# A change to a kernel

A Trainium2 kernel in raw Bass. Each change is traced through the code before it is run; then its result is given, and at the end why.

## The inputs

From the reference program:

~~~python
D_MODEL = 1024
BATCH = 1
SEQ = 256
DEPTH = 1
CHUNK = 64
N_MEM = 256
HEAD_DIM = 64
D_MIX = D_MODEL
FOX_HEADS = D_MIX // 2 // HEAD_DIM
CHK_HEADS = D_MIX // 2 // HEAD_DIM
D_FOX = FOX_HEADS * HEAD_DIM
D_CHK = CHK_HEADS * HEAD_DIM
LEFT_CHUNKS = 8
BAND = (LEFT_CHUNKS + 1) * CHUNK
MAX_REL = 128
N_REL = 2 * MAX_REL + 1
Q_BLOCK = 128
MEM_HEADS = 4
MEM_HEAD_DIM = D_MODEL // MEM_HEADS
D_FF = 4 * D_MODEL
EPS = 1e-6
D_IN = 3 * D_FOX + FOX_HEADS + 3 * D_CHK
GDN_HEAD_K = 128
GDN_HEAD_V = 128
GDN_HEADS = D_MODEL // GDN_HEAD_V
GDN_CONV = 4
GDN_CHUNK = 64
GDN_QK_DIM = GDN_HEADS * GDN_HEAD_K
GDN_V_DIM = GDN_HEADS * GDN_HEAD_V
GDN_CONV_DIM = 2 * GDN_QK_DIM + GDN_V_DIM
ATT_HEAD_DIM = 128
ATT_HEADS = D_MODEL // ATT_HEAD_DIM
ATT_KV_HEADS = 2
ATT_Q_DIM = ATT_HEADS * ATT_HEAD_DIM
ATT_KV_DIM = ATT_KV_HEADS * ATT_HEAD_DIM
IDX_HEADS = 8
IDX_DIM = 64
TOPK_MAX = 256
ROPE_THETA = 500000.0
ROPE_FRACTION = 4
D_FF_2 = 4 * D_MODEL
_drawn_inputs = setup_inputs
def setup_inputs(seed=0):
    out = dict(first_inputs(seed))
    for name, value in second_inputs(seed + 1).items():
        if name != "x":
            out[name + "_2"] = value
    return out
def setup_inputs(seed=0):
    import zlib
    import numpy as np
    out = dict(_drawn_inputs(seed))
    spreads = {}
    factors = {'norm_mix_g_2': 6.238,
     'gdn_norm_g_2': 8.0,
     'q_norm_g_2': 23.12,
     'k_norm_g_2': 22.991,
     'norm_mlp_g_2': 15.334}
    for name, (base, spread) in spreads.items():
        noise = np.random.default_rng([zlib.crc32(name.encode()), seed]).standard_normal(out[name].shape)
        drawn = base * np.exp(spread * noise) if base else spread * noise
        out[name] = __import__('jax').numpy.asarray(drawn.astype(out[name].dtype))
    for name, factor in factors.items():
        out[name] = (out[name] * factor).astype(out[name].dtype)
    return out
~~~

## The kernel

This version passes the check below. Parts that the changes do not touch are left out, as marked.

~~~python
from contextlib import ExitStack
import numpy as np
import concourse.bass as bass
from concourse import mybir
F32 = mybir.dt.float32
F32R = mybir.dt.float32r
ALU = mybir.AluOpType
ACT = mybir.ActivationFunctionType
AX_X = mybir.AxisListType.X
P = 128
S = 256
NT = S // P
D = 1024
KC = D // P
EPS = 1e-6
# ... lines 16 to 22 left out
GH, GD = 8, 128
AH, AKV, AD = 8, 2, 128
IH, ID = 8, 64
TOPK = 64
ROPE_THETA = 500000.0
AR, IR = AD // 8, ID // 8
RAW_SLOTS = 4
SPLIT_SLOTS = 3
AHEAD = SPLIT_SLOTS - 1
C_ID, C_CAUSAL, C_ZERO, C_SEL, C_DMASK = 0, 128, 384, 640, 648
C_LEVEL = C_DMASK + P
LEVELS = 7
C_COS = C_LEVEL + LEVELS * P
C_SIN = C_COS + NT * AR
C_ICOS = C_SIN + NT * AR
C_ISIN = C_ICOS + NT * IR
N_CONST = C_ISIN + NT * IR
O_FQ, O_FK, O_FV, O_F, O_CQ, O_CK, O_CV = 0, 512, 1024, 1536, 1544, 2056, 2568
O_QKV, O_Z, O_GAB, O_AQ, O_AKV, O_IQ, O_IKW, O_GA, O_GB = 0, 3072, 4096, 4112, 5136, 5648, 6160, 6232, 7256
# ... lines 42 to 52 left out
    for cc, cs, half in ((C_COS, C_SIN, AR), (C_ICOS, C_ISIN, IR)):
# ... lines 54 to 61 left out
    return np.ascontiguousarray(np.transpose(rel_bias[0][:, idx], (1, 0, 2)))
V_GAIN, V_NARROW = 0, 8 * KC
# ... lines 64 to 70 stand in the diff
    def rows(wgt, c0, n):
        return wgt[0][:, c0:c0 + n].reshape(KC, P, n).transpose(1, 0, 2)
    gains = [a["g_mem_kv"], a["g_mix_pre"], np.concatenate([a["g_fox_out"], a["g_chk_out"]], 1), a["g_mem_pre"],
             a["g_ff_pre"], a["norm_mix_g_2"], a["norm_mlp_g_2"], a["norm_mlp_g_2"]]
    narrow = np.concatenate([rows(a["w_in"], O_F, 8), rows(a["w_in_2"], O_GAB, 16), rows(a["w_in_2"], O_IKW, 72)], 2)
# ... lines 76 to 82 stand in the diff
        return w[name][0, k0 * P:(k0 + kc) * P, c0:c0 + n].rearrange("(c p) n -> p c n", p=P)
    def group(tag, form, name, c0, ncol, kchunks=KC):
        ids = []
        if form == "B":
            for c in range(c0, c0 + ncol, 256):
                ids.append(len(units))
                units.append(dict(form="B", src=rows(name, c, 256, 0, KC), banks=[None]))
        else:
            for c in range(c0, c0 + ncol, 512):
                for k in range(0, kchunks, 4):
                    ids.append(len(units))
                    units.append(dict(form="A", src=rows(name, c, 512, k, 4), k0=k, first=k == 0,
                                      last=k == kchunks - 4, banks=[None, None]))
        of[tag] = of.get(tag, []) + ids
# ... lines 97 to 107 left out
    group("mo", "A", "w_mo", 0, D)
    group("ff1", "A", "w_ff1", 0, 512)
    group("ff1", "B", "w_ff1", 512, FF - 512)
    group("ff2", "A", "w_ff2", 0, D, FF // P)
# ... lines 112 to 119 stand in the diff
    group("up", "A", "w_mlp_up_2", 0, 512)
    group("up", "B", "w_mlp_up_2", 512, FF - 512)
    group("down", "A", "w_mlp_down_2", 0, D, FF // P)
    bank, uses = 0, [0] * 4
# ... lines 124 to 138 left out
    def wait(self, eng, sem, k=1):
# ... lines 140 to 142 left out
def build_program(nc, w, consts, small, rel, out):
    units, of = weight_units(w)
    NU = len(units)
    ctx = ExitStack()
    with ctx:
        def sb(name, shape, dt=F32, at=ctx):
            return at.enter_context(nc.sbuf_tensor("s_" + name, shape, dt))
        def sem(name):
            return ctx.enter_context(nc.semaphore(name))
# ... lines 152 to 159 left out
        xn = sb("xn", [P, NT, D])
        cst = sb("cst", [P, N_CONST])
        sm = sb("sm", [P, N_SMALL])
        gcol = sm[:, V_GAIN:V_NARROW].rearrange("p (j c) -> p j c", c=KC)
# ... lines 164 to 169 stand in the diff
        ws_lo = sb("ws_lo", [P, KC, 96], F32R, at=n0)
        n0.close()
# ... lines 172 to 174 left out
        nmax = sb("nmax", [P, 56])
        rsum = sb("rsum", [P, 56])
        rinv = sb("rinv", [P, 56])
        half = sb("half", [P, 32])
# ... lines 179 to 189 left out
        conv_h = sb("conv_h", [P, 24, 4])
        hsum = sb("hsum", [P, 80])
        hrms = sb("hrms", [P, 80])
# ... lines 193 to 213 left out
        hid_v = sb("hid_v", [P, 2, 512], at=r2)
# ... lines 215 to 223 stand in the diff
        score = sb("score", [P, NT, S], at=b0)
        work = junk[:].rearrange("p (t s) -> p t s", t=NT)
# ... lines 226 to 249 stand in the diff
        b2.close()
        b3 = ExitStack()
        sb("under_APT", [P, NT * GH * 2 * P], at=b3)
        vnew = sb("vnew", [P, GH, GD], at=b3)
# ... lines 254 to 266 left out
        acc = [ctx.enter_context(nc.psum_tensor(f"acc{i}", [P, 512], F32)) for i in range(4)]
        aux = [ctx.enter_context(nc.psum_tensor(f"aux{i}", [P, 512], F32)) for i in range(4)]
# ... lines 269 to 281 left out
        sc_done, l_done, p_done, pt_done, ptc_done, pv_done, rinv_done, y_done = [sem(n) for n in (
            "sc_done", "l_done", "p_done", "pt_done", "ptc_done", "pv_done", "rinv_done", "y_done")]
# ... lines 284 to 288 left out
        g2_in, g2_a, g2_g, g2_tr, g2_ct, g2_sel, g2_tm, g2_eg = [sem("g2_" + n) for n in ("in", "a", "g", "tr", "ct", "sel", "tm", "eg")]
        set2_done, ik_done, rope_i, iqT_mm, iqT_copied = [sem(n) for n in (
            "set2_done", "ik_done", "rope_i", "iqT_mm", "iqT_copied")]
        idx_mm, idx_relu, idx_acc, aqk_ss, aqk_rms, aqk_scaled, aqk_done, aT_mm, aT_copied = [sem(n) for n in (
            "idx_mm", "idx_relu", "idx_acc", "aqk_ss", "aqk_rms", "aqk_scaled", "aqk_done", "aT_mm", "aT_copied")]
        conv_done, conv2_done, tanh_done, qkv_done = [sem(n) for n in ("conv_done", "conv2_done", "tanh_done", "qkv_done")]
        gate_tanh, tok_mm, tok_copied, tok_sq, tok_ss, tok_rms, tok_done = [sem(n) for n in (
            "gate_tanh", "tok_mm", "tok_copied", "tok_sq", "tok_ss", "tok_rms", "tok_done")]
# ... lines 297 to 306 left out
        GAIN = {"mem": 0, "mix": 1, "y": 2, "mpre": 3, "memo": None, "ff": 4, "mix2": 5, "merged": None, "mlp2": 6}
# ... lines 308 to 516 left out
        def nt_pe(pe, n, src, banks=range(4)):
# ... lines 518 to 534 left out
        def nt_dve(dve, n, hi, lo, banks=range(4)):
# ... lines 536 to 575 left out
        def y_act(act, t, g):
            N.wait(act, nt_tr)
            for c in range(4):
                k = 4 * g + c
                act.activation(h_hi[:, k, t * P:(t + 1) * P], Y_BANK[t][g][:, c * P:(c + 1) * P], ACT.Copy,
                               scale=gcol[:, GAIN["y"], k:k + 1]).then_inc(nt_hi, 1)
        def y_dve(dve, t, g):
            N.wait(dve, nt_hi, 4)
            for c in range(4):
                k, ts = 4 * g + c, slice(t * P, (t + 1) * P)
                dve.scalar_tensor_tensor(h_lo[:, k, ts], Y_BANK[t][g][:, c * P:(c + 1) * P], gcol[:, GAIN["y"], k:k + 1],
                                         h_hi[:, k, ts].bitcast(F32), ALU.mult, ALU.subtract).then_inc(nt_lo, 1)
        def evac_b(act, u, dst, scale=1.0):
            act.wait_ge(unit_done, u + 1)
            act.activation(dst, acc[units[u]["banks"][0]][:], ACT.Copy, scale=scale).then_inc(acc_free[units[u]["banks"][0]], 1)
        def evac_a(act, u, dsts, scale=1.0):
# ... lines 592 to 595 left out
        def bufs(i):
            return bufs1 if i < I_DSA else bufs2
        S_BANK, PT_BANK, V_BANK = (aux[0], aux[3]), aux[1], aux[2]
        def at_pe_scores(pe, i, it):
            if i >= 2:
                pe.wait_ge(l_done, i - 1)
            nk = it["nk"]
# ... lines 603 to 606 left out
        def at_dve_mask(dve, i, it):
            dve.wait_ge(sc_done, i + 1)
# ... lines 609 to 614 stand in the diff
            act.wait_ge(l_done, i + 1)
# ... lines 616 to 622 stand in the diff
            if i:
                pe.wait_ge(ptc_done, i)
            nb = it["nk"] // P
# ... lines 626 to 629 left out
        def at_dve_copy(dve, i, it):
# ... lines 631 to 634 left out
            dve.tensor_copy(bufs(i)[2][:, :, 0:nb, :], PT_BANK[:, 0:2 * nb * P].rearrange("p (j b s) -> p j b s", j=2, b=nb)).then_inc(ptc_done, 2)
            dve.reciprocal(rinv[:, i:i + 2], rsum[:, i:i + 2]).then_inc(rinv_done, 2)
        def at_pe_pv(pe, i, its):
# ... lines 638 to 640 left out
            for j, it in enumerate(its):
                nb, dv = it["nk"] // P, it["dv"]
# ... lines 643 to 645 left out
        def at_act_out(act, i, it):
            act.wait_ge(pv_done, i // 2 * 2 + 2)
            act.wait_ge(rinv_done, i // 2 * 2 + 2)
            dv = it["dv"]
# ... lines 650 to 680 left out
        def mem_items():
            items = []
            for t in range(NT):
                for h in range(MH):
                    ts = slice(t * P, (t + 1) * P)
                    items.append(dict(nk=S, scale=1.0, dv=MD,
                                      qk=[(mqT[:, 2 * h + c, ts], mkT[:, 2 * h + c, :]) for c in range(2)],
                                      bias=cst[:, C_ZERO:C_ZERO + S],
# ... lines 689 to 694 left out
        def dsa_items():
            items = []
            for t in range(NT):
# ... lines 698 to 705 stand in the diff
        DSA = dsa_items()
# ... lines 707 to 883 left out
        def advance_hi(act, u, q=None):
            if u + AHEAD < NU:
                unit_hi(act, u + AHEAD, q)
        def advance_lo(dve, u, q=None):
            if u + AHEAD < NU:
                unit_lo(dve, u + AHEAD, q)
        EVAC_B = {"fq": (fqT, 0.125), "fk": (fkT, 1.0), "cq": (cqT, 0.125), "ck": (ckT, 1.0), "mk": (mkT, 1.0), "mq": (mqT, 0.0625)}
# ... lines 891 to 972 left out
        def both(ap, n=NT):
            return ap.unsqueeze(1).broadcast_to([ap.shape[0], n] + list(ap.shape[1:]))
        g16 = [gate8[:, j, :].rearrange("p (t h) -> p t h", t=NT) for j in range(8)]
        BETA, EG, A_EXP = g16[7], g16[5], gate8[:, 3, 0:8]
# ... lines 977 to 999 left out
        def gates2_dve_sum(dve):
            dve.wait_ge(g2_tr, 1)
            for t in range(NT):
                ts = slice(t * P, (t + 1) * P)
                dve.tensor_tensor_scan(cum[:, ts], sel_a[0:8, ts], aux[3][0:8, ts], 0.0, ALU.mult, ALU.add)
            dve.drain()
            dve.tensor_copy(sel_r[0:8, :], cum[:]).then_inc(g2_ct, 1)
            dve.tensor_scalar(sel_a[32:40, :], cum[:], -1.0, None, ALU.mult).then_inc(g2_ct, 1)
        def gates2_pool(pool):
            pool.wait_ge(g2_ct, 2)
            pool.tensor_tensor(sel_l[0:40], both(sel_a[0:40, :], 8),
                               cst[0:40, C_SEL:C_SEL + 8].unsqueeze(2).broadcast_to([40, 8, S]), ALU.mult).then_inc(g2_sel, 1)
        def gates2_pe_tm(pe):
            pe.wait_ge(g2_ct, 2)
            for t in range(NT):
                i = pe.transpose(aux[3][:, t * 8:(t + 1) * 8], cum[:, t * P:(t + 1) * P], cst[0:8, C_ID:C_ID + 8])
            i.then_inc(g2_tm, 1)
# ... lines 1017 to 1033 stand in the diff
            for t in range(NT):
                c = t * 88 + 16
                act.activation(iqk[:, t, IH:IH + 2, :], both(aux[1][:, c:c + ID]), ACT.Copy).then_inc(ik_done, 1)
                act.activation(iw[:, t, :], aux[1][:, c + ID:c + ID + IH], ACT.Copy, scale=float(IH * ID) ** -0.5).then_inc(ik_done, 1)
        def idx_rope_dve(dve):
            wait_copied(dve, "iq")
            dve.wait_ge(ik_done, 2 * NT)
# ... lines 1041 to 1047 stand in the diff
            pe.wait_ge(g2_a, 4)
            pe.wait_ge(ik_done, 2 * NT)
            for j in range(IH // 2 + 1):
# ... lines 1051 to 1055 left out
        def idx_tr_act(act):
            for b in range(3):
                act.wait_ge(iqT_mm, b + 1)
                n = 2 if b < 2 else 1
                act.activation(iqkT[:, 2 * b:2 * b + n, :], aux[b][:, 0:n * S], ACT.Copy).then_inc(iqT_copied, 1)
        def idx_scores(eng, which, between):
            for j in range(NT * IH):
                t, h = j // IH, j % IH
                nk = (t + 1) * P
# ... lines 1065 to 1078 left out
                else:
# ... lines 1080 to 1083 left out
                    else:
                        dve.wait_ge(idx_acc, j)
                        dve.scalar_tensor_tensor(score[:, t, 0:nk], relu_i[:, h % 2, 0:nk], iw[:, t, h:h + 1], score[:, t, 0:nk],
                                                 ALU.mult, ALU.add).then_inc(idx_acc, 1)
                between(j)
        def topk_dve(dve, tick):
            sc, wk, sl = [[v[:, t, 0:(t + 1) * P] for t in range(NT)] for v in (score, work, selb)]
            dve.wait_ge(idx_acc, IH * NT)
            for t in range(NT):
                nk = (t + 1) * P
                dve.tensor_tensor(sc[t], sc[t], cst[:, C_CAUSAL + 2 * P - nk:C_CAUSAL + 2 * P], ALU.add)
            for r in range(TOPK // 8):
                src = sc if r == 0 else wk
                dve.drain()
                for t in range(NT):
                    dve.max(top8[:, t], src[t])
# ... lines 1100 to 1107 stand in the diff
            dve.drain()
# ... lines 1109 to 1123 stand in the diff
                wait_copied(act, "aq")
                act.wait_ge(idx_acc, NT * IH)
            for h in range(AH + AKV):
                i = t * (AH + AKV) + h
                if i >= 4:
# ... lines 1129 to 1148 stand in the diff
                    pe.wait_ge(aT_copied, 1)
                for hh in range(2):
                    for t in range(NT):
                        i = pe.transpose(aux[j % 4][:, hh * S + t * P:hh * S + (t + 1) * P], aqk[:, t, 2 * j + hh, :], ident())
                i.then_inc(aT_mm, 1)
        def aqk_act(act):
# ... lines 1155 to 1161 stand in the diff
            act.wait_ge(set2_done, 1)
            if j >= 2:
                act.wait_ge(conv_done, j - 1)
                act.wait_ge(conv2_done, j - 1)
            b = units[u]["banks"][0]
            act.activation(cin[:, j % 2, 3:3 + S], acc[b][:, 0:S], ACT.Copy)
            c = 2 * j + 1
            for tap in (3, 2, 1, 0):
                dst = qkvT[:, c, :] if tap == 3 else cprod[:, j % 2, tap, :]
                i = act.activation(dst, acc[b][:, S:2 * S], ACT.Copy, scale=conv_h[:, c, tap:tap + 1])
            i.then_inc(acc_free[b], 1)
        def conv_pool(pool, j):
            wait_read(pool, of["qkv"][j])
            c = 2 * j + 1
            for tap in (2, 1, 0):
                d = 3 - tap
                if d > 1:
                    pool.drain()
                i = pool.tensor_tensor(qkvT[:, c, d:S], qkvT[:, c, d:S], cprod[:, j % 2, tap, 0:S - d], ALU.add)
            i.then_inc(conv_done, 1)
        def conv_dve(dve, j):
            wait_read(dve, of["qkv"][j])
            c = 2 * j
            for tap in range(4):
                tw, src, dst = conv_h[:, c, tap:tap + 1], cin[:, j % 2, tap:tap + S], qkvT[:, c, :]
                if tap == 0:
                    i = dve.tensor_scalar(dst, src, tw, None, ALU.mult)
                else:
                    dve.drain()
                    i = dve.scalar_tensor_tensor(dst, src, tw, dst, ALU.mult, ALU.add)
            i.then_inc(conv2_done, 1)
        def qkv_act_tanh(act, j):
            act.wait_ge(conv_done, j + 1)
            act.wait_ge(conv2_done, j + 1)
            if j >= 2:
                act.wait_ge(qkv_done, j - 1)
            act.activation(tanh_c[:, j % 2, :], qkvT[:, 2 * j:2 * j + 2, :].rearrange("p m s -> p (m s)"), ACT.Tanh).then_inc(tanh_done, 1)
        def qkv_dve(dve, j):
            dve.wait_ge(tanh_done, j + 1)
            v = qkvT[:, 2 * j:2 * j + 2, :].rearrange("p m s -> p (m s)")
            dve.scalar_tensor_tensor(v, tanh_c[:, j % 2, :], 1.0, v, ALU.add, ALU.mult).then_inc(qkv_done, 1)
        def gate_act(act, tag, j):
            u = of[tag][j]
            act.wait_ge(unit_done, u + 1)
# ... lines 1206 to 1214 stand in the diff
            cs = slice(g * 512, (g + 1) * 512)
            base = {"z": 0, "ga": 4, "gb": 8}[tag] + 2 * g
            for t in range(NT):
                n, b = base + t, units[u]["banks"][t]
# ... lines 1219 to 1225 stand in the diff
                    i = dve.scalar_tensor_tensor(xn[:, t, cs], th, 1.0, xn[:, t, cs], ALU.add, ALU.mult)
                i.then_inc(acc_free[b], 1)
# ... lines 1228 to 1230 left out
        TOK = [(kind, n, g) for kind in (1, 0, 2) for n in range(NT) for g in range(2)]
        squares = kdec[:].rearrange("p (j h) d -> p j (h d)", j=2)
        def tok_pe(pe, b):
            kind, n, g = TOK[b]
            pe.wait_ge(qkv_done, {1: 8, 0: 8, 2: 12}[kind])
            if b >= 4:
                pe.wait_ge(tok_copied, b - 3)
# ... lines 1238 to 1240 left out
        def tok_act(act, b):
            kind, n, g = TOK[b]
            act.wait_ge(tok_mm, b + 1)
            if kind < 2:
                if b >= 2:
                    act.wait_ge(tok_ss, b - 1)
                act.activation(squares[:, b % 2, :], aux[b % 4][:], ACT.Square).then_inc(tok_sq, 1)
            dst = {1: khat, 0: qh, 2: vb}[kind][:, n, 4 * g:4 * g + 4, :]
            act.activation(dst, aux[b % 4][:].rearrange("p (h d) -> p h d", h=4), ACT.Copy).then_inc(tok_copied, 1)
        def tok_dve(dve, b):
            kind, n, g = TOK[b]
            if kind < 2:
# ... lines 1253 to 1284 stand in the diff
            for hh in range(4):
                i = pe.transpose(aux[b % 4][:, hh * P:(hh + 1) * P], src[:, n, 4 * g + hh, :], ident())
            i.then_inc(back_mm, 1)
        def back_act(act, b):
            kind, n, g = BACK[b]
            act.wait_ge(back_mm, b + 1)
            dst = khT[:, n, 4 * g:4 * g + 4, :] if kind == 0 else kbqT[:, n, kind - 1, 4 * g:4 * g + 4, :]
            act.activation(dst, aux[b % 4][:].rearrange("p (h s) -> p h s", h=4), ACT.Copy).then_inc(back_copied, 1)
        def dt_pe(pe, b):
# ... lines 1294 to 1297 left out
            for hh in range(4):
                ts = slice(n * P, (n + 1) * P)
# ... lines 1300 to 1476 left out
        def merge_act(act, n, g):
# ... lines 1478 to 1483 left out
            for hh in range(4):
                c = 52 + 8 * n + 4 * g + hh
                act.activation(junk[:, hh * P:(hh + 1) * P], vb[:, n, 4 * g + hh, :], ACT.Square,
                               accum_out=hsum[:, c:c + 1]).then_inc(o_ss, 1)
# ... lines 1488 to 1493 left out
        def merge_dve(dve, n, g):
# ... lines 1495 to 1502 left out
            dve.scalar_tensor_tensor(xn[:, n, cs], xn[:, n, cs], 0.5, vb[:, n, 4 * g:4 * g + 4, :].rearrange("p h d -> p (h d)"),
                                     ALU.mult, ALU.add).then_inc(merged_done, 1)
        def plain_add(dve, tag, g, tiles=range(NT)):
            for t in tiles:
                wait_piece(dve, tag, g, t)
                b, cs = units[half_unit(tag, g)]["banks"][t], slice(g * 512, (g + 1) * 512)
                if tag == "down":
                    dve.wait_ge(r2_done, NT + t + 1)
                    dve.scalar_tensor_tensor(x[:, t, cs], acc[b][:], r2_col("mlp2", t), x[:, t, cs], ALU.mult, ALU.add).then_inc(acc_free[b], 1)
                else:
                    dve.tensor_tensor(x[:, t, cs], x[:, t, cs], acc[b][:], ALU.add).then_inc(acc_free[b], 1)
        def wait_added(eng, tag, g, t):
            b, n = released(of[tag][(g + 1) * len(of[tag]) // 2 - 1])[t]
# ... lines 1516 to 1524 stand in the diff
            xr = w["x"][0].rearrange("(t p) d -> p t d", p=P)
            for t in range(NT):
                sp.dma_start(x[:, t, :], xr[:, t, :]).then_inc(x_in, 16)
            sp.dma_start(cst[:, 0:P], consts[:, 0:P]).then_inc(id_in, 16)
            sp.dma_start(sm[:, 0:V_NARROW], small[:, 0:V_NARROW]).then_inc(gain_in, 16)
            gpos = {of["fk"][0]: ("g_mix_post", 0), of["mo"][0]: ("g_mem_post", 4), of["ff2"][0]: ("g_ff_post", 8)}
            for u in range(NU):
                if u == 2:
                    sp.dma_start(sm[:, V_NARROW:], small[:, V_NARROW:]).then_inc(small_in, 16)
                    sp.dma_start(cst[:, P:], consts[:, P:]).then_inc(cst_in, 16)
# ... lines 1535 to 1545 left out
                dst = w_raw[u % RAW_SLOTS][:].rearrange("p (c n) -> p c n", c=units[u]["src"].shape[1])
# ... lines 1547 to 1554 left out
        def _(pool):
# ... lines 1556 to 1574 left out
            gates2_pool(pool)
# ... lines 1576 to 1584 stand in the diff
            merge_pool(pool, 1, 1)
# ... lines 1586 to 1588 left out
        def _(act):
# ... lines 1590 to 1673 left out
            def between(j):
                if j % 2:
# ... lines 1676 to 1717 stand in the diff
                    gate_tick(7 + b // 4)
# ... lines 1719 to 1767 left out
        def _(dve):
# ... lines 1769 to 1836 left out
            ff_dve(dve, "mo", "p_mo", "ff", 2)
# ... lines 1838 to 1844 stand in the diff
            advance_lo(dve, of["iq"][0])
            gates2_dve_in(dve)
            advance_lo(dve, of["iq"][1])
# ... lines 1848 to 1852 left out
            def between(j):
                if j % 2 == 0 and j or j == NT * IH - 1:
# ... lines 1855 to 1897 stand in the diff
                dt_dve(dve, b)
# ... lines 1899 to 1954 left out
        def _(pe):
# ... lines 1956 to 1959 left out
            def mm(tag, *js, hi=h_hi, lo=h_lo, fresh=False, parts=range(4)):
                for j in js or range(len(of[tag])):
                    first = fresh and j < (2 if units[of[tag][j]]["form"] == "A" else 1)
                    unit_mm(pe, of[tag][j], hi, lo, normed[0] - KC if first else None, parts)
# ... lines 1964 to 2071 left out
            mm("aq", 1)
            gates2_pe_tm(pe)
            def between(j):
# ... lines 2075 to 2082 stand in the diff
                for j, q in dsa_parts(i):
                    mm("qkv", j, parts=[q])
            attention_pe(pe, DSA, I_DSA, between)
# ... lines 2086 to 2094 stand in the diff
                    mm("ga", 3)
                if b == 7:
                    mm("gb", 0)
# ... lines 2098 to 2165 left out
~~~

## The check

Each version is built for the chip and then run in the instruction-level simulator with its race detector on. The run must end, and the outputs must be finite and agree with the reference within bounds. A version can fail by a data race, a semaphore race, a deadlock, NaN or inf, wrong values, a read of memory that it has not written, or a refusal by the build. The simulator fills memory that was never written with NaN and refuses most reads of bytes that still belong to an earlier tile.

## Change 1, to the kernel above

~~~diff
--- before.py
+++ after.py
@@ -64,7 +64,8 @@
 V_BC8 = V_NARROW + KC * 96
 V_HEAD = V_BC8 + 24
 V_CONV = V_HEAD + 3 * P
-N_SMALL = V_CONV + 24 * 4
+V_HCOL = V_CONV + 24 * 4
+N_SMALL = V_HCOL + 2
 def small_inputs(a):
     def chunks(g):
         return g.reshape(-1, P).T
@@ -76,7 +77,7 @@
     vectors = [a["b_fgt"], a["a_log_2"], a["dt_bias_2"], a["q_norm_g_2"], a["k_norm_g_2"], a["gdn_norm_g_2"]]
     return np.ascontiguousarray(np.concatenate(
         [chunks(g) for g in gains] + [narrow.reshape(P, -1)] + [np.repeat(v, P, 0) for v in vectors]
-        + [a["conv_w_2"][0].reshape(4, 24, P).transpose(2, 1, 0).reshape(P, -1)], 1))
+        + [a["conv_w_2"][0].reshape(4, 24, P).transpose(2, 1, 0).reshape(P, -1), a["q_norm_g_2"].T, a["k_norm_g_2"].T], 1))
 def weight_units(w):
     units, of = [], {}
     def rows(name, c0, n, k0, kc):
@@ -112,8 +113,10 @@
     group("akv", "A", "w_in_2", O_AKV, 512)
     group("iq", "A", "w_in_2", O_IQ, 512)
     group("aq", "A", "w_in_2", O_AQ, 1024)
-    group("qkv", "B", "w_in_2", O_QKV, 3 * D)
-    group("z", "A", "w_in_2", O_Z, D)
+    for g in range(2):
+        group("qkv", "B", "w_in_2", O_QKV + g * 512, 512)
+        group("z", "A", "w_in_2", O_Z + g * 512, 512)
+    group("qkv", "B", "w_in_2", O_QKV + D, 2 * D)
     group("ga", "A", "w_in_2", O_GA, D)
     group("gb", "A", "w_in_2", O_GB, D)
     group("out2", "A", "w_out_2", 0, D)
@@ -164,6 +167,7 @@
         ws_raw = sm[:, V_NARROW:V_BC8].rearrange("p (c n) -> p c n", c=KC)
         bc8 = sm[:, V_BC8:V_HEAD].rearrange("p (j h) -> p j h", h=8)
         ghead = sm[:, V_HEAD:V_CONV].rearrange("p (j d) -> p j d", d=P)
+        hcol = sm[:, V_HCOL:V_HCOL + 2]
         gpost = sb("gpost", [P, D])
         n0 = ExitStack()
         ws_hi = sb("ws_hi", [P, KC, 96], F32R, at=n0)
@@ -215,9 +219,14 @@
         r2.close()
         a0 = ExitStack()
         qkvT = sb("qkvT", [P, 24, S], at=a0)
+        i0 = ExitStack()
+        iqk = sb("iqk", [P, NT, IH + 2, ID], at=i0)
+        iqkT = sb("iqkT", [P, IH // 2 + 1, S], at=i0)
+        i0.close()
+        zg = sb("zg", [P, NT, D], at=a0)
         b0 = ExitStack()
+        aqT = sb("aqT", [P, AH, S], at=b0)
         bufs2 = softmax_buffers(b0, "2")
-        aqT = sb("aqT", [P, AH, S], at=b0)
         akT = sb("akT", [P, AKV, S], at=b0)
         av = sb("av", [P, NT, AKV * AD], at=b0)
         selb = sb("selb", [P, NT, S], at=b0)
@@ -226,24 +235,25 @@
         top8 = sb("top8", [P, NT, 8], at=b0)
         relu_i = sb("relu_i", [P, 2, S], at=b0)
         aqk = sb("aqk", [P, NT, AH + AKV, AD], at=b0)
-        iqk = sb("iqk", [P, NT, IH + 2, ID], at=b0)
         iw = sb("iw", [P, NT, IH], at=b0)
-        iqkT = sb("iqkT", [P, IH // 2 + 1, S], at=b0)
         rope_t = sb("rope_t", [P, 4, (AH + AKV) * AR], at=b0)
-        cin = sb("cin", [P, 2, 3 + S], at=b0)
-        tanh_c = sb("tanh_c", [P, 2, 512], at=b0)
+        rope_g = sb("rope_g", [P, 2, 4, NT, AR], at=b0)
         b0.close()
         b1 = ExitStack()
         khat = sb("khat", [P, NT, GH, GD], at=b1)
         kb = sb("kb", [P, NT, GH, GD], at=b1)
         qh = sb("qh", [P, NT, GH, GD], at=b1)
         vb = sb("vb", [P, NT, GH, GD], at=b1)
+        kdec = sb("kdec", [P, GH, GD], at=b1)
+        tanh_g = sb("tanh_g", [P, 2, 512], at=b1)
         Um1 = sb("Um1", [P, 2, 4, P], at=b1)
-        kdec = sb("kdec", [P, GH, GD], at=b1)
-        zg = sb("zg", [P, NT, D], at=b1)
-        tanh_g = sb("tanh_g", [P, 2, 512], at=b1)
         sqb = sb("sqb", [P, 2, 512], at=b1)
         b1.close()
+        c1 = ExitStack()
+        sb("under_conv", [P, 4 * NT * D + GH * GD + 2 * 512], at=c1)
+        cin = sb("cin", [P, 2, 3 + S], at=c1)
+        tanh_c = sb("tanh_c", [P, 2, 512], at=c1)
+        c1.close()
         b2 = ExitStack()
         APT = sb("APT", [P, NT, GH, 2, P], at=b2)
         DT = sb("DT", [P, NT, GH, P], at=b2)
@@ -609,6 +619,12 @@
             if i >= 2:
                 dve.wait_ge(p_done, i - 1)
             nk = it["nk"]
+            if "row" in it:
+                dve.tensor_tensor_reduce(out=bufs(i)[0][:, i % 2, 0:nk], in0=S_BANK[i % 2][:, 0:nk], in1=it["bias"], scale=1.0,
+                                         scalar=-3e38, op0=ALU.add, op1=ALU.max, accum_out=nmax[:, i:i + 1])
+                dve.drain()
+                dve.scalar_tensor_tensor(nmax[:, i:i + 1], nmax[:, i:i + 1], -1.0, it["row"], ALU.mult, ALU.mult).then_inc(l_done, 1)
+                return
             dve.tensor_tensor_reduce(out=bufs(i)[0][:, i % 2, 0:nk], in0=S_BANK[i % 2][:, 0:nk], in1=it["bias"], scale=-it["scale"],
                                      scalar=3e38, op0=ALU.add, op1=ALU.min, accum_out=nmax[:, i:i + 1]).then_inc(l_done, 1)
         def at_act_exp(act, i, it):
@@ -616,7 +632,7 @@
             if i >= 3:
                 act.wait_ge(pt_done, i - 2)
             nk = it["nk"]
-            act.activation(bufs(i)[1][:, i % 3, 0:nk], bufs(i)[0][:, i % 2, 0:nk], ACT.Exp, bias=nmax[:, i:i + 1], scale=-1.0,
+            act.activation(bufs(i)[1][:, i % 3, 0:nk], bufs(i)[0][:, i % 2, 0:nk], ACT.Exp, bias=nmax[:, i:i + 1], scale=it.get("row", -1.0),
                            accum_out=rsum[:, i:i + 1]).then_inc(p_done, 1)
         def at_pe_tr(pe, i, it):
             pe.wait_ge(p_done, i + 2)
@@ -698,8 +714,8 @@
                 for h in range(AH):
                     kv = h // (AH // AKV)
                     ts, nk = slice(t * P, (t + 1) * P), (t + 1) * P
-                    items.append(dict(nk=nk, scale=float(AD) ** -0.5, dv=AD, qk=[(aqT[:, h, ts], akT[:, kv, 0:nk])],
-                                      bias=selb[:, t, 0:nk],
+                    items.append(dict(nk=nk, dv=AD, qk=[(aqT[:, h, ts], akT[:, kv, 0:nk])],
+                                      bias=selb[:, t, 0:nk], row=hrms[:, (AH + AKV) * t + h:(AH + AKV) * t + h + 1],
                                       v=[av[:, b, kv * AD:(kv + 1) * AD] for b in range(t + 1)],
                                       out=xn[:, t, h * AD:(h + 1) * AD]))
             return items
@@ -1017,17 +1033,24 @@
         def gates2_act_eg(act):
             act.wait_ge(g2_tm, 1)
             act.activation(gate8[:, 5, :], aux[3][:, 0:16], ACT.Exp).then_inc(g2_eg, 1)
-        def rope(dve, v, heads, n, c_cos, c_sin, t):
-            cos, sin = [cst[:, c + t * n:c + (t + 1) * n].unsqueeze(1).broadcast_to([P, heads, n]) for c in (c_cos, c_sin)]
+        def rope(dve, v, t, parts):
+            n = parts[0][2][0].shape[-1]
+            heads = parts[-1][1]
             tmp = [rope_t[:, j, 0:heads * n].rearrange("p (h d) -> p h d", h=heads) for j in range(4)]
-            x1, x2 = v[:, :, 0:n], v[:, :, n:2 * n]
-            dve.tensor_tensor(tmp[0], x1, cos, ALU.mult)
-            dve.tensor_tensor(tmp[1], x2, sin, ALU.mult)
-            dve.tensor_tensor(tmp[2], x2, cos, ALU.mult)
-            dve.tensor_tensor(tmp[3], x1, sin, ALU.mult)
+            for j, o in enumerate((0, n, n, 0)):
+                for a, b, tables in parts:
+                    dve.tensor_tensor(tmp[j][:, a:b], v[:, a:b, o:o + n], tables[j].unsqueeze(1).broadcast_to([P, b - a, n]), ALU.mult)
             dve.drain()
-            dve.tensor_tensor(x1, tmp[0], tmp[1], ALU.subtract)
-            return dve.tensor_tensor(x2, tmp[2], tmp[3], ALU.add)
+            dve.tensor_tensor(v[:, :, 0:n], tmp[0], tmp[1], ALU.subtract)
+            return dve.tensor_tensor(v[:, :, n:2 * n], tmp[2], tmp[3], ALU.add)
+        def table(c, n, t):
+            return cst[:, c + t * n:c + (t + 1) * n]
+        def rope_gain_dve(dve):
+            for k in range(2):
+                for j, (c, o) in enumerate(((C_COS, 0), (C_SIN, AR), (C_COS, AR), (C_SIN, 0))):
+                    dve.tensor_tensor(rope_g[:, k, j], cst[:, c:c + NT * AR].rearrange("p (t n) -> p t n", t=NT),
+                                      both(ghead[:, k, o:o + AR]), ALU.mult)
+            dve.memset(hcol[0:2 * AR, :], 1.0)
         def ik_act(act):
             act.wait_ge(narrow_done, 2)
             act.wait_ge(g2_in, 1)
@@ -1041,7 +1064,8 @@
             for t in range(NT):
                 if t:
                     dve.wait_ge(rope_i, t)
-                rope(dve, iqk[:, t], IH + 2, IR, C_ICOS, C_ISIN, t).then_inc(rope_i, 1)
+                cos, sin = table(C_ICOS, IR, t), table(C_ISIN, IR, t)
+                rope(dve, iqk[:, t], t, [(0, IH + 2, (cos, sin, cos, sin))]).then_inc(rope_i, 1)
         def idx_tr_pe(pe):
             pe.wait_ge(rope_i, NT)
             pe.wait_ge(g2_in, 1)
@@ -1100,8 +1124,7 @@
                 dve.drain()
                 for t in range(NT):
                     dve.match_replace(wk[t], top8[:, t], src[t], NEG)
-                if r % 2:
-                    tick()
+                tick(r)
             dve.drain()
             for t in range(NT):
                 dve.tensor_tensor(wk[t], wk[t], sc[t], ALU.is_equal)
@@ -1109,15 +1132,13 @@
             for t in range(NT):
                 dve.tensor_scalar(sl[t], wk[t], NEG, None, ALU.mult)
             dve.drain()
-        def aqk_dve(dve, tick):
-            for t in range(NT):
-                dve.wait_ge(aqk_scaled, 10 * (t + 1))
-                dve.tensor_tensor(aqk[:, t, 0:AH], aqk[:, t, 0:AH], both(ghead[:, 0, :], AH), ALU.mult)
-                dve.tensor_tensor(aqk[:, t, AH:], aqk[:, t, AH:], both(ghead[:, 1, :], AKV), ALU.mult)
-                dve.drain()
-                rope(dve, aqk[:, t], AH + AKV, AR, C_COS, C_SIN, t).then_inc(aqk_done, 1)
-                dve.drain()
-                tick()
+        def aqk_dve(dve):
+            dve.wait_ge(aqk_ss, NT * (AH + AKV))
+            for t in range(NT):
+                if t:
+                    dve.drain()
+                rope(dve, aqk[:, t], t, [(0, AH, [rope_g[:, 0, j, t] for j in range(4)]),
+                                         (AH, AH + AKV, [rope_g[:, 1, j, t] for j in range(4)])]).then_inc(aqk_done, 1)
         def aqk_act_squares(act, t):
             if t == 0:
                 wait_copied(act, "akv")
@@ -1129,20 +1150,25 @@
                     act.wait_ge(aqk_ss, i - 3)
                 act.activation(relu_i[:, i // 2 % 2, (i % 2) * P:(i % 2 + 1) * P], aqk[:, t, h, :], ACT.Square,
                                accum_out=hsum[:, i:i + 1]).then_inc(aqk_ss, 1)
-        def aqk_act_scale(act, t):
+        def aqk_act_scale(act):
             act.wait_ge(aqk_rms, 1)
-            for h in range(AH + AKV):
-                c = 10 * t + h
-                act.activation(aqk[:, t, h, :], aqk[:, t, h, :], ACT.Copy, scale=hrms[:, c:c + 1]).then_inc(aqk_scaled, 1)
+            act.wait_ge(aqk_done, NT)
+            for t in range(NT):
+                for h in range(AH, AH + AKV):
+                    c = (AH + AKV) * t + h
+                    act.activation(aqk[:, t, h, :], aqk[:, t, h, :], ACT.Copy, scale=hrms[:, c:c + 1]).then_inc(aqk_scaled, 1)
         def aqk_pool(pool):
             pool.wait_ge(aqk_ss, NT * (AH + AKV))
-            pool.tensor_scalar(hsum[:, 0:20], hsum[:, 0:20], 1.0 / AD, EPS, ALU.mult, ALU.add)
+            v = hsum[:, 0:NT * (AH + AKV)].rearrange("p (t h) -> p t h", t=NT)
+            pool.tensor_scalar(v[:, :, 0:AH], v[:, :, 0:AH], AD * EPS, None, ALU.add)
+            pool.tensor_scalar(v[:, :, AH:], v[:, :, AH:], 1.0 / AD, EPS, ALU.mult, ALU.add)
             pool.drain()
             pool.tensor_tensor(hrms[:, 0:20], hsum[:, 0:20], half[:, 0:20], ALU.pow).then_inc(aqk_rms, 1)
-        def aqk_pe(pe, tick):
+        def aqk_pe(pe):
             for j in range(5):
                 if j == 0:
                     pe.wait_ge(aqk_done, NT)
+                    pe.wait_ge(aqk_scaled, NT * AKV)
                     pe.wait_ge(idx_relu, NT * IH)
                     pe.wait_ge(g2_eg, 1)
                 if j == 4:
@@ -1155,7 +1181,7 @@
             for j in range(5):
                 act.wait_ge(aT_mm, j + 1)
                 dst = aqT[:, 2 * j:2 * j + 2, :] if j < 4 else akT[:, 0:2, :]
-                act.activation(dst, aux[j % 4][:], ACT.Copy).then_inc(aT_copied, 1)
+                act.activation(dst, aux[j % 4][:], ACT.Copy, scale=hcol[:, j // 4:j // 4 + 1]).then_inc(aT_copied, 1)
         def qkv_act_in(act, j):
             u = of["qkv"][j]
             act.wait_ge(unit_done, u + 1)
@@ -1206,9 +1232,10 @@
             base = {"z": 0, "ga": 4, "gb": 8}[tag] + (j // 2) * 2
             for t in range(NT):
                 n = base + t
-                if n >= 2:
+                if tag == "gb" or j > 1 and tag == "ga":
                     wait_read(act, u - 2)
-                act.activation(tanh_g[:, n % 2, :], acc[units[u]["banks"][t]][:], ACT.Tanh, scale=0.5).then_inc(gate_tanh, 1)
+                cs = slice((j // 2) * 512, (j // 2 + 1) * 512)
+                act.activation(zg[:, t, cs] if tag == "z" else tanh_g[:, n % 2, :], acc[units[u]["banks"][t]][:], ACT.Tanh, scale=0.5).then_inc(gate_tanh, 1)
         def gate_dve(dve, tag, j):
             u = of[tag][j]
             g = j // 2
@@ -1219,7 +1246,7 @@
                 dve.wait_ge(gate_tanh, n + 1)
                 th = tanh_g[:, n % 2, :]
                 if tag == "z":
-                    i = dve.scalar_tensor_tensor(zg[:, t, cs], th, 1.0, acc[b][:], ALU.add, ALU.mult)
+                    i = dve.scalar_tensor_tensor(zg[:, t, cs], zg[:, t, cs], 1.0, acc[b][:], ALU.add, ALU.mult)
                 elif tag == "ga":
                     i = dve.scalar_tensor_tensor(zg[:, t, cs], th, 1.0, zg[:, t, cs], ALU.add, ALU.mult)
                 else:
@@ -1253,32 +1280,40 @@
                 dve.wait_ge(tok_sq, b + 1)
                 c = 20 + (0 if kind == 1 else 16) + 8 * n + 4 * g
                 dve.tensor_reduce(hsum[:, c:c + 4], squares[:, b % 2, :].rearrange("p (h d) -> p h d", d=GD), AX_X, ALU.add).then_inc(tok_ss, 1)
-        def tok_rms_pool(pool):
-            pool.wait_ge(tok_ss, 8)
-            pool.tensor_scalar(hsum[:, 20:52], hsum[:, 20:52], EPS, None, ALU.add)
+        def tok_rms_pool(pool, kind):
+            pool.wait_ge(tok_ss, 8 - 4 * kind)
+            c = 36 - 16 * kind
+            if kind:
+                pool.tensor_scalar(hsum[:, c:c + 16], hsum[:, c:c + 16], EPS, None, ALU.add)
+            else:
+                pool.tensor_scalar(hsum[:, c:c + 16], hsum[:, c:c + 16], EPS, float(GD), ALU.add, ALU.mult)
             pool.drain()
-            pool.tensor_tensor(hrms[:, 20:52], hsum[:, 20:52], half[:], ALU.pow)
-            pool.drain()
-            pool.tensor_scalar(hrms[:, 36:52], hrms[:, 36:52], float(GD) ** -0.5, None, ALU.mult).then_inc(tok_rms, 1)
+            pool.tensor_tensor(hrms[:, c:c + 16], hsum[:, c:c + 16], half[:, 0:16], ALU.pow).then_inc(tok_rms, 1)
         def per_head(ap):
             return ap.unsqueeze(2).broadcast_to([P, GH, GD])
-        def tok_scale_dve(dve, tick):
-            dve.wait_ge(tok_rms, 1)
-            dve.wait_ge(tok_copied, 12)
-            dve.wait_ge(g2_eg, 1)
-            for n in range(NT):
+        def tok_scale_dve(dve, k):
+            n = k % 2
+            if k == 0:
+                dve.wait_ge(tok_rms, 1)
+                dve.wait_ge(tok_copied, 8)
+                dve.wait_ge(g2_eg, 1)
+            if k < 2:
                 dve.tensor_tensor(khat[:, n], khat[:, n], per_head(hrms[:, 20 + 8 * n:28 + 8 * n]), ALU.mult).then_inc(tok_done, 1)
+            elif k < 4:
+                dve.wait_ge(tok_done, n + 1)
+                dve.tensor_tensor(kb[:, n], khat[:, n], per_head(BETA[:, n, :]), ALU.mult).then_inc(tok_done, 1)
+            elif k < 6:
+                dve.wait_ge(tok_rms, 2)
                 dve.tensor_tensor(qh[:, n], qh[:, n], per_head(hrms[:, 36 + 8 * n:44 + 8 * n]), ALU.mult).then_inc(tok_done, 1)
-                dve.wait_ge(tok_done, 4 * n + 1)
-                dve.tensor_tensor(kb[:, n], khat[:, n], per_head(BETA[:, n, :]), ALU.mult).then_inc(tok_done, 1)
-                tick()
+            else:
+                dve.wait_ge(tok_copied, 12)
                 dve.tensor_tensor(vb[:, n], vb[:, n], per_head(BETA[:, n, :]), ALU.mult).then_inc(tok_done, 1)
-                if n == 0:
-                    tick()
         BACK = [(kind, n, g) for kind in range(3) for n in range(NT) for g in range(2)]
         def back_pe(pe, b):
             kind, n, g = BACK[b]
-            pe.wait_ge(tok_done, 4 * n + (1, 3, 2)[kind])
+            pe.wait_ge(tok_done, 2 * kind + n + 1)
+            if b < 4:
+                pe.wait_ge(tok_copied, 9 + b)
             if b >= 4:
                 pe.wait_ge(back_copied, b - 3)
             src = (khat, kb, qh)[kind]
@@ -1516,9 +1551,10 @@
             eng.wait_ge(acc_free[b], n)
         GATES = [("z", j) for j in range(4)] + [("ga", j) for j in range(4)] + [("gb", j) for j in range(4)]
         def gate_pair(q):
-            return GATES[q - 1] if q >= 2 and q % 2 == 0 else None
+            return GATES[q - 1] if q >= 6 and q % 2 == 0 else None
+        TOPK_UNITS = [("qkv", 0), ("qkv", 1), ("z", 0), ("z", 1), ("qkv", 2), ("qkv", 3), ("z", 2), ("z", 3)]
         def dsa_parts(i):
-            return [(6 + q // 4, q % 4) for q in range(3 * i, 3 * i + 3) if q < 6 * 4]
+            return [(4 + q // 4, q % 4) for q in range(3 * i, 3 * i + 3) if q < 6 * 4]
         block = ctx.enter_context(nc.Block())
         @block.sync
         def _(sp):
@@ -1576,9 +1612,12 @@
             conv_pool(pool, 0)
             conv_pool(pool, 1)
             aqk_pool(pool)
-            for j in range(2, 12):
+            for j in range(2, 10):
                 conv_pool(pool, j)
-            tok_rms_pool(pool)
+            tok_rms_pool(pool, 1)
+            conv_pool(pool, 10)
+            conv_pool(pool, 11)
+            tok_rms_pool(pool, 0)
             inv_pool(pool, 0, lambda l: None)
             inv_pool(pool, 1, lambda l: merge_pool(pool, 0, l - 5) if l in (5, 6) else None)
             merge_pool(pool, 1, 0)
@@ -1676,42 +1715,53 @@
                     advance_hi(act, of["aq"][2 + j // 8], j // 2 % 4)
             idx_scores(act, "act", between)
             evacuate(act, "aq", 3)
-            def qkv_tick(j):
-                advance_hi(act, of["qkv"][j])
-                qkv_act_in(act, j)
-                if j >= 2:
-                    qkv_act_tanh(act, j - 2)
-            for j in range(6):
-                qkv_tick(j)
-                if j in (0, 1):
-                    aqk_act_squares(act, j)
-                if j in (3, 4):
-                    aqk_act_scale(act, j - 3)
-            aqk_act(act)
+            for k, (tag, j) in enumerate(TOPK_UNITS):
+                advance_hi(act, of[tag][j])
+                if k < 2:
+                    aqk_act_squares(act, k)
+                if k in (2, 3, 6, 7):
+                    qkv_act_tanh(act, k - 2 if k < 4 else k - 4)
+                if k == 4:
+                    aqk_act_scale(act)
+                if tag == "qkv":
+                    qkv_act_in(act, j)
+                elif j % 2:
+                    gate_act(act, tag, j)
+                if k == 5:
+                    aqk_act(act)
             def between(i):
                 for j, q in dsa_parts(i):
                     advance_hi(act, of["qkv"][j], q)
-                    if j > 6 and q == 0:
+                    if j > 4 and q == 0:
                         qkv_act_in(act, j - 1)
-                    if j > 6 and q == 2:
-                        qkv_act_tanh(act, j - 3)
+                    if j > 5 and q == 2:
+                        qkv_act_tanh(act, j - 2)
             attention_act(act, DSA, I_DSA, between)
-            qkv_act_in(act, 11)
-            qkv_act_tanh(act, 9)
+            qkv_act_in(act, 9)
+            qkv_act_tanh(act, 8)
             def gate_tick(q):
                 advance_hi(act, of[GATES[q][0]][GATES[q][1]])
                 if gate_pair(q):
                     gate_act(act, *gate_pair(q))
-            for b in range(12):
+            for b in range(3):
                 tok_act(act, b)
-                if b == 7:
-                    act.wait_ge(qkv_done, 12)
-                if b % 3 == 2:
-                    gate_tick(b // 3)
-                if b in (2, 5):
-                    qkv_act_tanh(act, 10 + b // 3)
-            for q in range(4, 7):
-                gate_tick(q)
+            advance_hi(act, of["qkv"][10])
+            qkv_act_tanh(act, 9)
+            for b in range(3, 6):
+                tok_act(act, b)
+            advance_hi(act, of["qkv"][11])
+            qkv_act_in(act, 10)
+            for b in range(6, 8):
+                tok_act(act, b)
+            gate_tick(4)
+            qkv_act_in(act, 11)
+            qkv_act_tanh(act, 10)
+            gate_tick(5)
+            qkv_act_tanh(act, 11)
+            act.wait_ge(qkv_done, 12)
+            for b in range(8, 12):
+                tok_act(act, b)
+            gate_tick(6)
             for b in range(12):
                 back_act(act, b)
                 if b % 4 == 3:
@@ -1838,7 +1888,8 @@
             hidden_dve(dve, "ff1")
             turn_dve(dve, "ff2", "p_ff2", "mix2", 3, h_hi, h_lo)
             dve.memset(cin[:, :, 0:3], 0.0)
-            dve.tensor_scalar(conv_h[:], sm[:, V_CONV:].rearrange("p (c k) -> p c k", k=4), 0.5, None, ALU.mult)
+            rope_gain_dve(dve)
+            dve.tensor_scalar(conv_h[:], sm[:, V_CONV:V_HCOL].rearrange("p (c k) -> p c k", k=4), 0.5, None, ALU.mult)
             dve.tensor_scalar(gq4[:], ghead[:, 2, :], 0.25, None, ALU.mult).then_inc(set2_done, 1)
             advance_lo(dve, of["akv"][0])
             advance_lo(dve, of["akv"][1])
@@ -1855,43 +1906,56 @@
                     q = (j - 1) // 2
                     advance_lo(dve, of["aq"][2 + q // 4], q % 4)
             idx_scores(dve, "dve", between)
-            ticks = [0]
-            def qkv_tick(j):
-                advance_lo(dve, of["qkv"][j])
-                if j >= 1:
-                    conv_dve(dve, j - 1)
-                if j >= 3:
-                    qkv_dve(dve, j - 3)
-            def tick():
-                qkv_tick(ticks[0])
-                ticks[0] += 1
+            def tick(k):
+                tag, j = TOPK_UNITS[k]
+                advance_lo(dve, of[tag][j])
+                if k in (1, 2, 5, 6):
+                    conv_dve(dve, TOPK_UNITS[k - 1][1])
+                if k in (3, 4, 7):
+                    qkv_dve(dve, TOPK_UNITS[k - 3][1])
+                if k == 4:
+                    gate_dve(dve, "z", 1)
+                if k == 3:
+                    aqk_dve(dve)
             topk_dve(dve, tick)
-            aqk_dve(dve, tick)
             def between(i):
+                if i == 0:
+                    gate_dve(dve, "z", 3)
+                    qkv_dve(dve, 3)
                 for j, q in dsa_parts(i - 1) if i else []:
                     advance_lo(dve, of["qkv"][j], q)
-                    if q == 1:
+                    if j > 4 and q == 1:
                         conv_dve(dve, j - 1)
-                    if q == 3:
-                        qkv_dve(dve, j - 3)
+                    if j > 5 and q == 3:
+                        qkv_dve(dve, j - 2)
             attention_dve(dve, DSA, I_DSA, between)
-            qkv_dve(dve, 9)
-            conv_dve(dve, 11)
+            conv_dve(dve, 9)
+            qkv_dve(dve, 8)
             def gate_tick(q):
                 advance_lo(dve, of[GATES[q][0]][GATES[q][1]])
                 if gate_pair(q):
                     gate_dve(dve, *gate_pair(q))
-            for b in range(12):
+            for b in range(3):
                 tok_dve(dve, b)
-                if b % 3 == 2:
-                    gate_tick(b // 3)
-                if b in (2, 5):
-                    qkv_dve(dve, 10 + b // 3)
-            ticks = [4]
-            def tick():
-                gate_tick(ticks[0])
-                ticks[0] += 1
-            tok_scale_dve(dve, tick)
+            advance_lo(dve, of["qkv"][10])
+            qkv_dve(dve, 9)
+            for b in range(3, 6):
+                tok_dve(dve, b)
+            advance_lo(dve, of["qkv"][11])
+            conv_dve(dve, 10)
+            for b in range(6, 8):
+                tok_dve(dve, b)
+            gate_tick(4)
+            conv_dve(dve, 11)
+            qkv_dve(dve, 10)
+            gate_tick(5)
+            tok_scale_dve(dve, 0)
+            qkv_dve(dve, 11)
+            for k in range(1, 4):
+                tok_scale_dve(dve, k)
+            gate_tick(6)
+            for k in range(4, 8):
+                tok_scale_dve(dve, k)
             for q in range(7, 10):
                 gate_tick(q)
             for b in range(4):
@@ -2075,8 +2139,10 @@
                 if j % 2:
                     mm("aq", 2 + j // 8, parts=[j // 2 % 4])
             idx_scores(pe, "pe", between)
-            mm("qkv", *range(6))
-            aqk_pe(pe, None)
+            for k, (tag, j) in enumerate(TOPK_UNITS):
+                mm(tag, j)
+                if k == 5:
+                    aqk_pe(pe)
             pe.wait_ge(aT_copied, 5)
             wait_copied(pe, "akv")
             def between(i):
@@ -2086,9 +2152,11 @@
             pe.wait_ge(y_done, I_DSA + len(DSA))
             for b in range(12):
                 tok_pe(pe, b)
-                if b % 3 == 2:
-                    mm("z", b // 3)
-            mm("ga", 0, 1, 2)
+                if b in (2, 5):
+                    mm("qkv", 10 + b // 3)
+                if b == 7:
+                    mm("ga", 0, 1)
+            mm("ga", 2)
             for b in range(12):
                 back_pe(pe, b)
                 if b == 3:
~~~

### Trace

**1. Hunks in order, no judgement.**
- Host and `sm`: two columns at `V_HCOL`; `hcol` views them.
- Units: `qkv` and `z` interleave; `of["qkv"]` stays q,k,v.
- SBUF: `iqk`, `iqkT` under `zg`; `aqT` first in `b0`; new `rope_g`; `kdec`, `tanh_g` before `Um1`; `cin`, `tanh_c` at `c1`.
- Attention: `row` path, in `nmax` and the Exp scale.
- `rope`, `rope_gain_dve`; q/k norm in `aqk_*`; `hcol` scales the transposed copy.
- Gates: z's tanh goes into `zg`; the `wait_read` condition changes.
- `tok_rms_pool` split; `tok_scale_dve` by step; `back_pe` counts.
- Schedules of Pool, ACT, DVE and PE.

**2. `hcol`.** The host adds `q_norm_g_2.T` and `k_norm_g_2.T`. The same arrays go through `np.repeat(v, P, 0)` into 128-wide rows of P, so they are [1,128] and the transposes are [128,1]. `sm[:, V_NARROW:]` carries them in by DMA. `conv_h` now stops at `V_HCOL`, 96 columns, as 24×4 needs. `dve.memset(hcol[0:2 * AR, :], 1.0)` writes partitions 0–31. Is ACT's read ordered? `qkv_act_in` waits `set2_done`, whose increment sits on a later DVE instruction, and `aqk_act` follows at k = 5. The Trainium skill calls the VectorE queue strict FIFO. Ordered. How DVE is ordered after `small_in` is not printed, but neighbouring `conv_h` and `gq4` read the same transfer.

**3. Norm algebra.** Pool gives q `(ss + AD*EPS)^-0.5`, which is rms⁻¹·AD^-0.5, and k `(ss/AD+EPS)^-0.5`. Products j = 0..3 use x1·cos·g[0:16], x2·sin·g[16:32], x2·cos·g[16:32], x1·sin·g[0:16]; subtract and add give the rotation of gained values. Dimensions 32–127 get their gain from `hcol[:, j // 4]`: 0 for j = 0..3, 1 for j = 4. k's row scale commutes with rope. Correct. `rope_t` holds 160 per j, and 10·16 = 160 fits.

**4. Softmax.** Formerly out = -scale·(S+b), accumulated by min. Now out = S+b with max from -3e38, `nmax` becomes -max·row, and Exp takes row·out + nmax. Row is positive, so the maximum stays the maximum. A `drain` separates the accumulator from its reader, the kind of pair the VectorE page's stale read-after-write warning is about. `l_done` still counts one per item. Only one input is in PSUM. Does DVE see `hrms` written? Pool `aqk_rms` → ACT wait → `aqk_scaled` → PE wait of 4 → `sc_done` → DVE. That chain closes it; ACT waited directly.

**5. Memory, in floats past `qkvT`.** `iqk` 0–1280, `iqkT` 1280–2560, `zg` 0–2048, `aqT` from 2048. `zg` is first written by ACT at k = 3, after every relu of `idx_scores`, so PE has read `iqkT`. `aqT` is written after `aT_mm`, behind `idx_relu` 16. No overlap in time.
From the `b0` base: without `bufs2` the members sum to 8096. The indices used imply 2·256 + 3·256 + 2·2·128 = 1792, total 9888; its allocation is not printed. `cin` starts at 4·2048+1024+1024 = 10240, past it, so `cin`'s early zeros and the conv buffers survive attention. `tanh_g` at 9216 overlays `rope_t` and `rope_g`; only ga and gb write it now, after attention. The old and new `b1` ends are equal: 6144+2048+12288 = 6144+14336. `tanh_c` lies under `Um1` and `sqb`, whose uses follow `qkv_done` 12. `b3`'s left-out tail cannot be checked.

**6. Top-k phase, order against deadlock.** PE: qkv0, qkv1, z0, z1, qkv2, qkv3, `aqk_pe`, z2, z3, matching the unit order. DVE runs `tick(0..7)`, as 64/8 = 8.
- Tick 3: `qkv_dve(0)` needs tanh 0 (ACT k = 2), which needs conv 0 (tick 1). `aqk_dve` needs `aqk_ss` 20, reached at ACT k = 1.
- ACT k = 4 waits `aqk_done` 2, from tick 3. ACT k = 5 waits `aT_mm`; PE gets there after qkv3, whose split is advanced at z1.
- z2 reuses z0/z1's banks, released by `gate_dve("z",1)` at tick 4. Advance z3 needs z2, which follows `aqk_pe`, fed by ACT k = 5.
- Tick 7: `qkv_dve(2)` needs tanh 2 (ACT k = 6), needing conv 2 (tick 5).
No cycle.

**7. Attention fill.** Units 4–9 in twelfths. The tightest wait is tanh 5: ACT reaches it at j = 7, q = 2, index 14, `between(4)`; conv 5 is DVE's j = 6, q = 1, index 9, one call of `between` late, also `between(4)`. Can DVE get there without ACT's later work? Its masks for items 8 and 9 need p_done 7 and 8, at most eight earlier exps, and conv 5's input came from ACT `between(2)`. The interleaving lines are left out, yet nothing printed needs ACT past `between(4)`. Other pairs: conv 4 at DVE 2 for ACT 3, conv 6 at 5 for 6, conv 7 at 6 for 7. `qkv_act_in(6)` at ACT 4 needs conv 4. The leftovers in 9, tanh 8, conv 9 and qkv 8 are issued right after.

**8. Token phase.** TOK order 1,0,2: `tok_ss` reaches 4 for k and 8 for q, matching `8 - 4 * kind`; columns 20 and 36 match. q: `((ss+EPS)·128)^-0.5` equals the old product. Pool's first wait needs tok 3, behind DVE `qkv_dve(9)`, which needs conv 9, already earlier on Pool. PE: qkv10 after tok 2 and qkv11 after tok 5, both split during attention; ga0 and ga1 need advance qkv10 and qkv11, issued on ACT after tok 2 and tok 5. tok 8 waits `qkv_done` 12: DVE `qkv_dve(11)` follows only `tok_scale_dve(0)`, which needs `tok_rms` 1 and `tok_copied` 8. Free.
`back_pe` wants 2·kind+n+1: khat 1,2, kb 3,4, qh 5,6, as issued. Its new wait `9 + b` frees the aux banks of tok 8–11, which `tok_done` no longer implies. `vb` waits `tok_copied` 12. Hidden partial waits on `tok_done` are not visible; the total remains 8.

**9. Gates.** z tanh goes to `zg[:, t, cs]`, then DVE reads `zg` and acc after `gate_tanh` n+1. ga j = 1 uses both `tanh_g` slots first, so no wait; ga 3 waits ga 1's release, gb 1 waits ga 3's. `gate_pair` now starts at q = 6, since z1 and z3 are called by hand. Every pair occurs once.

**10. Weighing.** No fault is met. The riskiest access is z's tanh written over the dead `iqk`/`iqkT`; it closes because ACT has finished `idx_scores(act, "act", between)` before writing. What remains open is the left-out overlay tail and the attention interleave. The forecast is a pass.

Verdict before the run: it passes the check (chance of passing: 82 in 100).

### Result

The version passed the check. It also gave the right result on a Trainium2 chip.

## Why change 1 passed

A near version failed with a data race:

~~~text
PsumBankConflict: PSUM bank conflict (core 0): PE WRITE(aux0) and the earlier Activation READ(aux0) both use PSUM bank 4, partitions 0-31, and nothing orders them: the earlier instruction is Activation instruction #607 and engine PE is only synchronized with Activation instructions through #606.
Prior Instruction I-1956 : ACT Activation wait:S[tok_mm]>=9 out=[dt.float32@s_vb_set:[[2048, 128], [1, 512]]] in=[dt.float32@aux0_set:[[512, 128], [1, 512]], 0, 1, 0] func=ActivationFunctionType.Copy  update:S[tok_copied]++1
[cut]
~~~

From that version to this one:

~~~diff
--- before.py
+++ after.py
@@ -1313,4 +1313,6 @@
             kind, n, g = BACK[b]
             pe.wait_ge(tok_done, 2 * kind + n + 1)
+            if b < 4:
+                pe.wait_ge(tok_copied, 9 + b)
             if b >= 4:
                 pe.wait_ge(back_copied, b - 3)
~~~

The place that broke in the near version is the reuse of PSUM bank `aux[b % 4]` when PE moves from `tok_pe` to `back_pe`. The old `tok_scale_dve` waited `tok_copied` 12 before its first `tok_done`, so any `tok_done` told PE that all twelve ACT copies had ended. The change waits only for 8 at `k == 0`. `tok_done` 1 therefore says nothing about the copies of tok 8 to 11, which read `aux[0]` to `aux[3]`.

The near version had only the `tok_done` wait for `b < 4`. Its message names the pair: a PE write to aux0 against an ACT Copy into `vb_set` with `tok_mm` >= 9. That copy is tok 8 (kind 2), and its own increment takes `tok_copied` to 9. PE was ordered only through the ACT instruction before it.

`pe.wait_ge(tok_copied, 9 + b)` asks for 9, 10, 11 and 12 at b = 0 to 3, exactly the copy that last reads each bank. From b = 4 on, `back_copied` guards the reuse.

The message supplies the bank rule; the PSUM page agrees that TensorE and ScalarE must not touch one bank and quadrant together. The page says a collision raises an error and can return wrong data. No run of the near version on a chip is shown.

The trace in hindsight. The forecast was right. Step 8 decided it: it saw that `tok_done` no longer implies the copies of tok 8–11 and named the `9 + b` wait. Step 10 ranked the `zg` overlay as riskier; the near run shows a break at the bank hand-over.

Step 7, "in twelfths", is false: `q // 4, q % 4` splits six units into quarters, 24 parts, three for each of the first eight values of `i`.

Step 8, "follows only `tok_scale_dve(0)`", is false: `conv_dve(dve, 11)`, `qkv_dve(dve, 10)` and `gate_tick(5)` also precede it on DVE.

The bank reuse of z0/z1 (step 6), the attention interleave (step 7), the size of `bufs2` and the overlay tail (step 5) rested on left-out lines or inferred sizes; the pass shows no fault there.

To carry over. When a wait that gated a whole phase is lowered so the phase can start early, list every PSUM bank whose reuse it ordered by implication. Check that each first new writer waits for that bank's own last reader, as `9 + b` does here.
